# A change to a kernel

A Trainium2 kernel in raw Bass. Each change is traced through the code before it is run; then its result is given, and at the end why.

## The inputs

From the reference program:

~~~python
D_MODEL = 1024
BATCH = 1
SEQ = 256
DEPTH = 1
ATT_HEAD_DIM = 128
ATT_HEADS = 8
ATT_WIDTH = ATT_HEADS * ATT_HEAD_DIM
MOBA_BLOCK = 256
MOBA_TOPK = 3
MOBA_QCHUNK = 64
REL_BUCKETS = 32
REL_MAX_DIST = 2048
MLSTM_HEADS = 4
MLSTM_WIDTH = D_MODEL
MLSTM_HEAD_DIM = MLSTM_WIDTH // MLSTM_HEADS
MLSTM_CHUNK = 64
QKV_BLOCK = 4
CONV_WIDTH = 4
MIX_WIDTH = ATT_WIDTH + MLSTM_WIDTH
IN_COLS = 4 * ATT_WIDTH + 2 * MLSTM_WIDTH
RMS_EPS = 1e-6
LN_EPS = 1e-5
_first_inputs = first_inputs
_narrow_inputs = first_inputs
CHUNK = 64
Q_BLOCK = 128
HEAD_DIM = 64
N_DIFF_HEADS = 4
N_SB_HEADS = 8
DIFF_WIDTH = N_DIFF_HEADS * 2 * HEAD_DIM
SB_WIDTH = N_SB_HEADS * HEAD_DIM
MIX_WIDTH_2 = DIFF_WIDTH + SB_WIDTH
IN_WIDTH = 3 * MIX_WIDTH_2
D_FF = 4 * D_MODEL
ROPE_THETA = 10000.0
NORM_EPS = 1e-6
N_MOD = 6
DEPTH_3 = 2
MEM_LEN = 256
MEM_HEADS = 4
MEM_WIDTH = MEM_HEADS * HEAD_DIM
MIX_WIDTH_3 = D_MODEL
CONV_CH = MIX_WIDTH_3 - MEM_WIDTH
CONV_WIDTH_3 = 31
SWA_Q_HEADS = 12
WINDOW = 128
def setup_inputs(seed=0):
    out = dict(first_inputs(seed))
    for name, value in second_inputs(seed + 1).items():
        if name != "x":
            out[name + "_2"] = value
    for name, value in third_inputs(seed + 2).items():
        if name != "x":
            out[name + "_3"] = value
    return out
def setup_inputs(seed=0):
    import zlib
    import numpy as np
    out = dict(_drawn_inputs(seed))
    spreads = {}
    factors = {'mix_norm_g_2': 6.391,
     'lambda_q1_2': 3.499,
     'lambda_k1_2': 3.386,
     'lambda_k2_2': 3.326,
     'diff_subln_g_2': 3.196,
     'ffn_norm_g_2': 3.861,
     'mem_norm_g_3': 2.861,
     'mem_k_norm_g_3': 4.863,
     'cv_memq_norm_g_3': 5.591,
     'sw_k_norm_g_3': 2.979,
     'sw_memq_norm_g_3': 6.935}
    for name, (base, spread) in spreads.items():
        noise = np.random.default_rng([zlib.crc32(name.encode()), seed]).standard_normal(out[name].shape)
        drawn = base * np.exp(spread * noise) if base else spread * noise
        out[name] = jnp.asarray(drawn.astype(out[name].dtype))
    for name, factor in factors.items():
        out[name] = (out[name] * factor).astype(out[name].dtype)
    return out
~~~

## The kernel

This version passes the check below. Parts that the changes do not touch are left out, as marked.

~~~python
from contextlib import ExitStack
import numpy as np
import concourse.bass as bass
from concourse import mybir
F32 = mybir.dt.float32
F32R = mybir.dt.float32r
I32 = mybir.dt.int32
ALU = mybir.AluOpType
ACT = mybir.ActivationFunctionType
AX = mybir.AxisListType.X
P = 128
S = 256
NT = S // P
D = 1024
KC = D // P
HEADS1, DH1 = 8, 128
MH, MD = 4, 256
H64 = 64
NDIFF, NSB = 4, 8
FF2 = 4096
CONV, CONVW = 768, 31
CC = CONV // P
# ... lines 23 to 28 stand in the diff
FFD = 2816
NEXP, FFE = 8, 3584
EXTRA = (2 * S) // (P + 1)
NROUND = NEXP + EXTRA
RING = 7
PIECE = 2048
# ... lines 35 to 39 left out
ROUND_PIECES = [p for g in range(GROUPS + 1) for p in
# ... lines 41 to 44 left out
FFN = {"ff": ffn_order(("ff1",), "ff2", FF2 // 256), "dn": ffn_order(("gate", "up"), "down", FFD // 256)}
# ... lines 46 to 50 left out
SPLIT_SLOTS = 3
# ... lines 52 to 110 left out
    at, out, n = {}, [], 0
    parts = {k: parts[k] for k in EARLY + tuple(k for k in parts if k not in EARLY)}
    for k, a in parts.items():
        at[k] = (n, n + a.shape[1])
# ... lines 115 to 117 left out
class Signal:
    def __init__(self, name, sem, val, base):
        self.name, self.sem, self.val, self.base = name, sem, val, base
# ... lines 121 to 140 left out
    def sig(self, name, *key, by=1):
        self.n[name] = self.n.get(name, 0) + by
        self.seen[(name,) + key] = self.n[name]
        return Signal(name, self.sem(name), self.value(name, self.n[name]), self.n[name])
    def at(self, name, *key):
        v = self.known.seen[(name,) + key] if self.known else 1
        return self.sem(name), self.value(name, v)
# ... lines 148 to 150 left out
class Jobs:
# ... lines 152 to 155 left out
    def bank(self, *key):
        return self.number(*key) % 4
    def fill(self, pe, *key):
        n = self.n
        self.seen[key] = n
        self.n += 1
        if n >= 4:
            name = f"drained{n % 4}"
            pe.wait_ge(self.c.sem(name), self.c.value(name, n // 4))
        return n % 4
# ... lines 166 to 170 left out
    def full(self, *key):
        n = self.number(*key)
        name = f"filled{n % 4}"
        return self.c.sem(name), self.c.value(name, n // 4 + 1)
    def free(self, *key):
        n = self.number(*key)
        name = f"drained{n % 4}"
        self.c.n[name] = max(self.c.n.get(name, 0), n // 4 + 1)
        return Signal(name, self.c.sem(name), self.c.value(name, n // 4 + 1), n // 4 + 1)
    def emptied(self, *key):
        n = self.number(*key)
        name = f"drained{n % 4}"
        return self.c.sem(name), self.c.value(name, n // 4 + 1)
class Stream:
    def __init__(self, count, known=None):
        self.c, self.known, self.n, self.number, self.freed = count, known, 0, {}, {}
        self.slot, self.landing, self.halves = [0] * RING, {}, {}
    def free(self, key, signal):
        n = self.number[key]
        self.freed[n] = (signal.name, signal.base)
    def half_free(self, hp, signal):
        self.halves[hp] = (signal.name, signal.base)
    def half_wait(self, hp, ahead=0):
# ... lines 194 to 203 left out
    def ffn_used(self, stage, hp):
        name, v = self.known.halves[stage, hp] if self.known else ("ff_used", 1)
        return self.c.sem(name), v
    def place(self, key):
        return self.known.landing[key][0] if self.known else 0
    def landed(self, key, ahead=0):
# ... lines 210 to 212 left out
    def ready(self, key):
        s, v = self.known.landing[key] if self.known else (0, 16)
        return self.c.sem(f"landed{s}"), v
def program(nc, A, out, const_at, known=None, upto=9):
    c = Count(known[0] if known else None)
    J = Jobs(c, known[1] if known else None)
    W = Stream(c, known[2] if known else None)
    ctx = ExitStack()
    with ctx:
# ... lines 222 to 225 left out
        def sb(name, *shape, dt=F32):
            return ctx.enter_context(nc.sbuf_tensor(name, [P, *shape], dt))
        n_early, n_consts = max(const_at[k][1] for k in EARLY), max(b for _, b in const_at.values())
        consts = sb("consts", n_consts)
        def C(name, n=0):
            a, b = const_at[name]
            v = consts[:, a:b]
            return v.rearrange("p (a b) -> p a b", a=n) if n else v
        ident, ones = C("ident"), C("ones")
        with ExitStack() as phase:
            ring_r = phase.enter_context(nc.sbuf_tensor("ring_r", [P, RING, PIECE], F32R))
        ring = sb("ring", RING, PIECE)
        xres = sb("xres", NT, D)
        with ExitStack() as phase:
            nrm_r = phase.enter_context(nc.sbuf_tensor("nrm_r", [P, NT, D], F32R))
# ... lines 241 to 269 left out
        with ExitStack() as phase:
            def sa(name, *shape):
                return phase.enter_context(nc.sbuf_tensor(name, [P, *shape], F32))
# ... lines 273 to 276 left out
            hT = sa("hT", KC, S)
            junk = sa("junk", D)
        with ExitStack() as phase:
            def sp_(name, *shape, dt=F32R):
                return phase.enter_context(nc.sbuf_tensor(name, [P, *shape], dt))
            rows_hi_last = sp_("rows_hi_last", 2, D)
# ... lines 283 to 289 stand in the diff
            dT_lo = sp_("dT_lo", KC, S)
            probT_r = sp_("probT_r", 2, 512)
            dT_hi = sp_("dT_hi", KC, S)
            junk_r = sp_("junk_r", D)
        with ExitStack() as phase:
            def se(name, *shape, dt=F32):
                return phase.enter_context(nc.sbuf_tensor(name, [P, *shape], dt))
            w_hi, w_lo = se("w_hi", SPLITS, PIECE // 2, dt=F32R), se("w_lo", SPLITS, PIECE // 2, dt=F32R)
            with ExitStack() as inner:
                def sf(name, *shape, dt=F32R):
                    return inner.enter_context(nc.sbuf_tensor(name, [P, *shape], dt))
# ... lines 301 to 303 left out
        with ExitStack() as phase:
            def sm(name, *shape, dt=F32R):
                return phase.enter_context(nc.sbuf_tensor(name, [P, *shape], dt))
# ... lines 307 to 313 left out
        ps = [ctx.enter_context(nc.psum_tensor(f"bank{i}", [P, 512], F32)) for i in range(4)]
# ... lines 315 to 349 left out
        memkT, memv = U(15, 2, S), U(15, NT, 256, off=512)
        memx, memT = U(12, NT, D), U(12, KC, S)
        uT, cT = U(0, CC, S), U(2, CC, S)
        mqT, mq2 = U(4, 2, S), U(4, 512, off=512)
        sg3 = U(8, 4, 512)
        lnw = U(10, 2, S)
# ... lines 356 to 361 stand in the diff
        mix3 = U(13, 8, S)
        diag = U(12, DIAGS, P)
        ffa = {"ff": U(15, 2, 512), "dn": U(12, 2, 512)}
        hsq = U(7, 2, 512)
        rsw = U(11, 2, 512)
# ... lines 367 to 385 left out
        for g, group in enumerate(vgroups):
            r, loads = 0, []
            for name, n in group:
# ... lines 389 to 393 left out
                else:
                    first = 96 if g == 3 else 0
# ... lines 396 to 399 left out
        def vec(name, i=0):
            g, r = vat[name]
            if name == "cv_dw_w_3" and i >= 96:
                g, r, i = 3, 0, i - 96
            return vcol[:, g, r + i:r + i + 1]
# ... lines 405 to 408 left out
        def _(sp):
# ... lines 410 to 413 left out
            base = [None]
            def piece(key, *loads):
# ... lines 416 to 429 left out
                for dst, src in loads:
                    sp.dma_start(dst(ring[:, s, :]), src).then_inc(c.sem(f"landed{s}"), 16)
# ... lines 432 to 495 left out
            if upto >= 5:
                base[0], slot0 = W.n, list(W.slot)
                gate, up, down = (A[f"sw_we_{x}_3"].rearrange("a e (k p) n -> (a e) p k n", p=P) for x in ("gate", "up", "down"))
# ... lines 499 to 532 left out
        def _(pe):
# ... lines 534 to 547 left out
            def done(last, *key):
                s = J.filled(*key)
                last.then_inc(s.sem, 1)
                return s
            def free(keys, signal):
                for k in keys:
                    W.free(k, signal)
# ... lines 555 to 589 left out
            def cols_T(stage, name, col, cols=512, fresh=None):
                w, keys = chunks(name, col, cols)
                for q in range(cols // 256):
                    s = proj_T(stage, w, q * 256, col // 256 + q, fresh=None if q else fresh)
                free(keys, s)
# ... lines 595 to 602 left out
            def in_half(hp):
                g, half = hp // 4, hp % 4
# ... lines 605 to 610 left out
                hi, lo = (w[:, hp % SPLIT_SLOTS, :].rearrange("p (k n) -> p k n", k=2) for w in (d_hi, d_lo))
                for q in range(2):
                    for k in range(2):
                        kk = 2 * half + k
# ... lines 615 to 678 left out
            def head_rms(stage, *qs):
                for q in qs:
                    pe.wait_ge(*c.at("squares", stage, q))
                    b = J.fill(pe, stage, q)
                    done(mm(ps[b][:, :], C("half"), hsq[:, q % 2, :], start=True, stop=True), stage, q)
# ... lines 684 to 686 left out
                done(nc.tensor.transpose(ps[b][:, 0:r], vrows[g][0:r, :], ident[0:r, 0:r]), "vec", g)
# ... lines 688 to 814 left out
            def b1_out(k):
                first, last_ = k == B1_ORDER_OUT[0], k == B1_ORDER_OUT[-1]
                lo = ring_r[:, W.place(("w_out", k)), :].rearrange("p (k n) -> p k n", k=2)
                for t in range(NT):
                    for h in range(2):
                        for j in range(2):
# ... lines 821 to 824 left out
                            hi, cs = rows_hi[k][j], slice(h * 512, (h + 1) * 512)
# ... lines 826 to 957 left out
            def ffn(stage):
# ... lines 959 to 967 left out
                for p, (name, g) in enumerate(FFN[stage]):
# ... lines 969 to 973 left out
                    if rows:
                        if g == n - 1:
                            for x in range(2 * NT):
                                t, h = x // 2, x % 2
                                for half in range(2):
                                    hi, lo = split(2 * p + half)
# ... lines 980 to 988 left out
                        for half in range(2):
                            hp = 2 * p + half
                            hi, lo = split(hp)
# ... lines 992 to 998 left out
                    else:
                        for half in range(2):
                            hp = 2 * p + half
                            hi, lo = split(hp)
                            hi, lo = (w.rearrange("p (k n) -> p k n", k=4) for w in (hi, lo))
                            for k in range(4):
                                kk = 4 * half + k
                                if p == 0 and stage == "dn":
                                    pe.wait_ge(*c.at("h_split", "cvf", kk))
                                elif p == 0 and kk % 2 == 0:
                                    pe.wait_ge(*c.at("h_split", "ffn2", kk // 2))
# ... lines 1010 to 1052 left out
            def cm_out(i):
# ... lines 1054 to 1059 left out
                            last = mm(ps[b][m:m + 64, t * P:(t + 1) * P], memv[:, k, h * 64:(h + 1) * 64],
                                      probT[:, h % 2, (2 * t + k) * P:(2 * t + k + 1) * P], start=(k == 0), stop=(k == 1))
                done(last, "cmO", i)
            def conv_taps(k):
                for d in range(CONVW):
                    n = CONV_TAPS.index((k, d))
# ... lines 1066 to 1089 stand in the diff
            pe.wait_ge(*J.emptied("cvp", 2))
            conv_taps(4)
            cm_out(1)
            conv_taps(5)
            b = J.fill(pe, "cmean")
            for k in range(CC):
# ... lines 1096 to 1098 left out
            for i in range(2):
                pe.wait_ge(*J.emptied("cmO", i))
# ... lines 1101 to 1115 left out
            for k in range(3):
                lo = ring_r[:, W.place(("cv_out", k)), :].rearrange("p (k n) -> p k n", k=2)
                for t in range(NT):
                    for h in range(2):
                        for j in range(2):
# ... lines 1121 to 1124 left out
                            hi, cs = cv_hi[k][j], slice(h * 512, (h + 1) * 512)
# ... lines 1126 to 1128 left out
                        if k == 2 and t + h < 2:
                            last.then_inc(c.sig("sums", "cv", 2 * t + h).sem, 1)
# ... lines 1131 to 1307 left out
            with pe.Fori(0, n_rounds) as r:
# ... lines 1309 to 1318 left out
                def widen(key, weight, g):
                    b = J.fill(pe, key, g)
                    for q in range(4):
                        hp = 2 * ROUND_PIECES.index((weight, g, q // 2)) + q % 2
                        hi, lo = split(hp)
# ... lines 1324 to 1337 left out
                def narrow(g):
                    pe.wait_ge(*J.emptied("xt", g))
                    for k in range(4 * g, 4 * g + 4):
                        hp = 2 * ROUND_PIECES.index(("xdown", k // 2)) + k % 2
                        hi, lo = split(hp)
# ... lines 1343 to 1394 left out
        def _(act):
            def do(ins, s=None):
                s = s or c.sig("act_step")
                ins.then_inc(s.sem, 1)
                act.wait_ge(s.sem, s.val)
            def go(ins, s):
                ins.then_inc(s.sem, 1)
# ... lines 1402 to 1411 left out
            def copy(dst, key, cols=512, lo=0, rows=slice(0, P), func=ACT.Copy):
                act.wait_ge(*J.full(*key))
                do(f(dst, ps[J.bank(*key)][rows, lo:lo + cols], func), J.free(*key))
            def pair(buf, q):
                return buf[:, 2 * q:2 * q + 2, :].rearrange("p a b -> p (a b)")
# ... lines 1417 to 1430 left out
            def head_rms(stage, raws, q0=0):
                for q, raw in enumerate(raws, q0):
                    if q >= 2:
                        act.wait_ge(*J.full(stage, q - 2))
                    do(f(hsq[:, q % 2, :], raw, ACT.Square), c.sig("squares", stage, q))
                    act.wait_ge(*J.full(stage, q))
                    if q >= 2:
                        act.wait_ge(*c.at("head_normed", stage, q - 2))
                    do(f(rsw[:, q % 2, :], ps[J.bank(stage, q)][:, :], ACT.Sqrt, scale=1.0 / H64, bias=C("eps")[:, 0:1]),
                       J.free(stage, q))
# ... lines 1441 to 1493 left out
            def rows_high(k):
# ... lines 1495 to 1499 left out
                elif n >= 2:
                    if n == len(B1_ORDER_OUT) - 1:
                        act.wait_ge(*J.full("b1S", HEADS1 - 1))
# ... lines 1503 to 1530 left out
            def gains(stage, gain):
                for q in (1, 3):
                    act.wait_ge(*J.full(stage, q))
                    for j in range(2):
                        k = 2 * q + j
                        do(f(hT[:, k, :], ps[J.bank(stage, q)][:, j * S:(j + 1) * S], ACT.Copy, scale=gain(k)), J.free(stage, q) if j else None)
            def high_gains(stage, gain, shift=None, hi=hT_hi):
                def take(q):
                    act.wait_ge(*J.full(stage, q))
# ... lines 1540 to 1554 left out
            def split_high(upto):
                for hp in range(split_at[0], upto):
                    key = SPLIT_KEYS[hp // 2]
                    if hp % 2 == 0:
                        act.wait_ge(*W.ready(key))
# ... lines 1560 to 1650 left out
            act.wait_ge(*J.full("ddO", NDIFF - 1))
            def high_parts(stage):
                at_ = [0]
                def high(upto):
                    for hp in range(at_[0], min(upto, 2 * len(FFN[stage]))):
                        key = W.ffn_key(stage, hp // 2)
                        if hp % 2 == 0:
                            act.wait_ge(*W.ready(key))
                        if hp >= SPLITS:
                            act.wait_ge(*W.ffn_used(stage, hp - SPLITS))
# ... lines 1661 to 1664 left out
            def ffn(stage, high, name_in, func):
                for p, (name, g) in enumerate(FFN[stage]):
                    high(2 * p + SPLITS + 1)
                    if name == name_in:
                        if g >= 2:
                            act.wait_ge(*c.at("f_ready", stage, g - 2))
                        copy(ffa[stage][:, g % 2, :], (name, g), func=func)
            high = high_parts("ff")
            high(SPLITS)
# ... lines 1674 to 1688 stand in the diff
                    do(f(logit[:, h, t * S:(t + 1) * S], ps[J.bank("cmS", h)][:, t * S:(t + 1) * S], ACT.Exp, scale=H64 ** -0.5,
                         bias=smx[:, h, t:t + 1], accum_out=smx[:, h, 2 + t:3 + t]), J.free("cmS", h) if t else None)
            def memory(stage):
                for i in range(MEMH + 3):
                    if i < MEMH:
                        exps(stage, i, T512, i % 4)
                    if 2 <= i < MEMH + 2:
                        probs_T(stage, i - 2, T512, stage + "O")
                    if i >= 3:
                        m, h = 64 * ((i - 3) % 2), i - 3
                        copy(mix3[m:m + 64, 6 + h // 2, :], (stage + "O", h), S, rows=slice(m, m + 64))
            def taps(first, end):
                for n in range(first, end):
                    if n >= DIAGS:
                        act.wait_ge(*c.at("tap_used", n - DIAGS))
                    k, d = CONV_TAPS[n]
                    col = vec("cv_dw_w_3", CC * (CONVW - 1 - d) + k)
                    go(f(diag[:, n % DIAGS, :], ident, ACT.Copy, scale=col), c.sig("tap_ready", n))
            def gate(g):
                key = ("cvp", 3 + g)
                act.wait_ge(*J.full(*key))
# ... lines 1710 to 1736 stand in the diff
            for k in range(CC):
                act.wait_ge(*c.at("centred", k))
                do(f(sq3[:, k, :], cT[:, k, :], ACT.Square), c.sig("cvar_in", k))
            cv_high(2)
            act.wait_ge(*J.full("cvar"))
            do(f(lnw[:, 1, :], ps[J.bank("cvar")][:, 0:S], ACT.Sqrt, scale=1.0 / CONV, bias=C("eps")[:, 1:2]), J.free("cvar"))
# ... lines 1743 to 1752 left out
            for q in range(KC // 2):
                act.wait_ge(*J.full("cvf", q))
# ... lines 1755 to 1761 left out
            def sw_take(key, n, *parts):
                act.wait_ge(*J.full(*key))
                x = ps[J.bank(*key)]
                if n == 4:
                    act.wait_ge(*J.full("swr", 0))
# ... lines 1767 to 1769 left out
            def sw_root(g):
                act.wait_ge(*J.full("swr", g))
# ... lines 1772 to 1783 left out
            for i in range(SW_PAIRS + SM_PAIRS + 2):
# ... lines 1785 to 1804 left out
                if i >= 2:
                    if i >= 4:
                        act.wait_ge(*J.full("aO", i - 4))
# ... lines 1808 to 1812 left out
            for hp in range(AHEAD):
                if hp % 2 == 0:
                    act.wait_ge(*W.ready(ROUND_PIECES[hp // 2]))
# ... lines 1816 to 1825 left out
            for q in range(2):
                act.wait_ge(*J.full("hgfirst", q))
# ... lines 1828 to 1830 left out
            with act.Fori(0, n_rounds) as r:
# ... lines 1832 to 1849 left out
                def act_high(g):
                    act.wait_ge(*J.full("xt", g))
# ... lines 1852 to 1859 left out
                for g in range(GROUPS):
                    first = 2 * ROUND_PIECES.index(("xgate", g, 0))
# ... lines 1862 to 1870 left out
                for q in range(2):
                    act.wait_ge(*J.full("hgnext", q))
# ... lines 1873 to 1884 left out
        def _(dve):
            v = nc.vector
            def do(ins, s=None):
                s = s or c.sig("vec_step")
                ins.then_inc(s.sem, 1)
                dve.wait_ge(s.sem, s.val)
# ... lines 1891 to 1894 left out
            def bank(*key):
                dve.wait_ge(*J.full(*key))
                return ps[J.bank(*key)]
            def pair(buf, q):
                return buf[:, 2 * q:2 * q + 2, :].rearrange("p a b -> p (a b)")
# ... lines 1900 to 1911 left out
            def gains(stage, gain, shift=None, n=KC, dst=hT, k0=0, every=1):
                for q in range(0, n // 2, every):
                    b = bank(stage, q)
                    for j in range(2):
                        k = 2 * q + j
                        do(v.tensor_scalar(dst[:, k0 + k, :], b[:, j * S:(j + 1) * S], gain(k), shift(k) if shift else None,
                                           ALU.mult, ALU.add if shift else ALU.bypass), J.free(stage, q) if j else None)
# ... lines 1919 to 1923 left out
                    do(v.tensor_scalar(x, b[:, 0:n], scale, None, ALU.mult), J.free(stage + "S", i))
                else:
                    do(v.scalar_tensor_tensor(x, b[:, 0:n], scale, bias, ALU.mult, ALU.add), J.free(stage + "S", i))
# ... lines 1927 to 1941 left out
            def head_normed(stage, raws, gain, q0=0):
                for q, raw in enumerate(raws, q0):
                    dve.wait_ge(*J.emptied(stage, q))
                    do(v.reciprocal(rsw[:, q % 2, :], rsw[:, q % 2, :]))
                    do(v.scalar_tensor_tensor(raw, raw, gain[q - q0], rsw[:, q % 2, :], ALU.mult, ALU.mult),
                       c.sig("head_normed", stage, q))
# ... lines 1948 to 1961 left out
            def scale_x(stage, t, h):
                r = st[:, 4 * NORMS.index(stage) + 2 + t:4 * NORMS.index(stage) + 3 + t]
                cs = slice(h * 512, (h + 1) * 512)
# ... lines 1965 to 1998 left out
            def low_parts(stage):
                at_ = [0]
                def low(upto):
# ... lines 2002 to 2050 left out
            def ada(*places):
                ga, ra = vat["ada_b_2"]
                for g in (ADA[x] for x in places):
                    b, part, half = bank("ada", g), g // 2, g % 2
# ... lines 2055 to 2090 left out
            go = c.sig("gates_in")
# ... lines 2092 to 2156 left out
            def rows_low(k):
                for j in range(2):
                    dve.wait_ge(*c.at("rows_high", k, j))
                    x, cs = W.place(("w_out", k)), slice(j * D, (j + 1) * D)
# ... lines 2161 to 2192 left out
            def split_low(upto):
                for hp in range(split_at[0], upto):
                    key = SPLIT_KEYS[hp // 2]
                    dve.wait_ge(*c.at("d_hi", hp))
                    lo, s = (hp % 2) * (PIECE // 2), c.sig("d_lo", hp)
                    v.tensor_tensor(d_lo[:, hp % SPLIT_SLOTS, :], ring[:, W.place(key), lo:lo + PIECE // 2],
                                    d_hi[:, hp % SPLIT_SLOTS, :].bitcast(F32), ALU.subtract).then_inc(s.sem, 1)
# ... lines 2200 to 2203 left out
            def post1(t, h):
# ... lines 2205 to 2207 left out
                cs = slice(h * 512, (h + 1) * 512)
# ... lines 2209 to 2230 left out
            def stick_logs(i):
                z, sp_, lb = sz[i % 3], sx[i % 3], sl[i % 3]
# ... lines 2233 to 2277 left out
            for hp in range(n_halves):
# ... lines 2279 to 2298 left out
                if hp == 15:
                    dve.wait_ge(*J.full("sbo", 1))
# ... lines 2301 to 2308 left out
                if hp == 19:
                    stick_mask(3)
                    dve.wait_ge(*J.full("sbo", 5))
# ... lines 2312 to 2316 left out
                if hp == 22:
                    dve.wait_ge(*J.full("sbo", NSB - 1))
# ... lines 2319 to 2331 left out
            low = low_parts("ff")
# ... lines 2333 to 2340 left out
            for p, (name, g) in enumerate(FFN["ff"]):
                low(2 * p + SPLITS + 1)
                if name == "ff1":
                    x = ffa["ff"][:, g % 2, :]
                    dve.wait_ge(*J.emptied("ff1", g))
                    do(v.tensor_tensor(x, x, x, ALU.mult))
                    f_split("ff", g)
                    if g == 8 and upto >= 3:
                        dve.wait_ge(c.sem("mem_in"), 16)
                        norm("mem", memx)
                    if g == 12 and upto >= 3:
                        gains("mem", lambda k: vec("mem_norm_g_3", k), dst=memT)
            add = add_sums("ff", "final2", ("ff_used", "ff", 2 * len(FFN["ff"]) - 1), gf)
# ... lines 2354 to 2359 stand in the diff
            dve.wait_ge(c.sem("final_gain_in"), 16)
            invert("final2", 0)
            final2(0, 0)
            final2(0, 1)
            add(1, 1)
            invert("final2", 1)
            final2(1, 0)
            invert("cv", 0)
            scale_x("cv", 0, 0)
            final2(1, 1)
            scale_x("cv", 0, 1)
            invert("cv", 1)
            scale_x("cv", 1, 0)
# ... lines 2373 to 2380 stand in the diff
                for j in range(2):
                    do(v.scalar_tensor_tensor(uT[:, 2 * g + j, :], b[:, j * S:(j + 1) * S], vec("cv_b_glu_3", 2 * g + j),
                                              sg3[:, g, j * S:(j + 1) * S], ALU.add, ALU.mult), J.free("cvp", g) if j else None)
            def conv_first(k):
                v.tensor_scalar(cT[:, k, :], uT[:, k, :], vec("cv_dw_w_3", CC * (CONVW - 1) + k), vec("cv_dw_b_3", k), ALU.mult, ALU.add)\
                    .then_inc(c.sig("conv_step", k, 0).sem, 1)
            def conv_tap(k, y, d, after):
                dve.wait_ge(*c.at("conv_step", *after))
                s = c.sig("conv_step", k, d)
                v.scalar_tensor_tensor(y[:, d:S], uT[:, k, 0:S - d], vec("cv_dw_w_3", CC * (CONVW - 1 - d) + k), y[:, d:S],
                                       ALU.mult, ALU.add).then_inc(s.sem, 1)
            def conv_two(ks, d0, d1):
                for d in range(d0, d1):
                    for k in ks:
                        if d == 0:
                            conv_first(k)
                        else:
                            conv_tap(k, cT[:, k, :], d, (k, d - 1))
            def conv_ready(ks):
                for k in ks:
                    dve.wait_ge(*c.at("conv_step", k, CONVW - 1))
                    do(v.tensor_copy(xtr[:, 6, k:k + 1], ones[:, 0:1]), c.sig("cmean_in", k))
            def cm_max(h):
                do(v.tensor_reduce(smx[:, h, 0:2], bank("cmS", h)[:, :].rearrange("p (a b) -> p a b", a=2), AX, ALU.max, negate=True))
                do(v.tensor_scalar(smx[:, h, 0:2], smx[:, h, 0:2], H64 ** -0.5, None, ALU.mult), c.sig("cm_max", h))
            def cm_probs(h):
                dve.wait_ge(*J.emptied("cmS", h))
                do(v.reciprocal(smx[:, h, 4:6], smx[:, h, 2:4]))
                for t in range(NT):
# ... lines 2410 to 2432 stand in the diff
            def memory(stage, between=lambda i: None):
                for i in range(MEMH + 1):
                    if i < MEMH:
                        logits(stage, i, T512, i % 4, H64 ** -0.5, None)
                    between(i)
                    if i >= 1:
                        probs(stage, i - 1, T512, (i - 1) % 4)
            def cv_low(k):
                for j in range(2):
                    dve.wait_ge(*c.at("cv_high", k, j))
                    x, cs = W.place(("cv_out", k)), slice(j * D, (j + 1) * D)
# ... lines 2444 to 2447 left out
            for k in CONV_PE:
                dve.wait_ge(*c.at("tap_used", (k - 3) * CONVW - 1))
                do(v.tensor_scalar(cT[:, k, :], acc[k - 4][:, 0:S], vec("cv_dw_b_3", k), None, ALU.add), c.sig("cmean_in", k))
            do(v.tensor_scalar(lnw[:, 0, :], bank("cmean")[:, 0:S], 1.0 / CONV, None, ALU.mult), J.free("cmean"))
            for k in range(CC):
                v.tensor_tensor(cT[:, k, :], cT[:, k, :], lnw[:, 0, :], ALU.subtract).then_inc(c.sig("centred", k).sem, 1)
# ... lines 2454 to 2461 left out
            low = low_parts("dn")
            low(SPLITS)
            norm_x("cvf", add_sums("cv", "cvf", ("piece_used", "cv", 2)), late=True)
            for q in range(KC // 2):
                dve.wait_ge(*c.at("h_high", "cvf", q))
                for j in range(2):
                    k = 2 * q + j
                    s = c.sig("h_split", "cvf", k)
                    v.scalar_tensor_tensor(hT_lo[:, k, :], ps[J.bank("cvf", q)][:, j * S:(j + 1) * S], vec("cv_ffn_norm_g_3", k),
                                           hT_hi[:, k, :].bitcast(F32), ALU.mult, ALU.subtract).then_inc(s.sem, 1)
                do(v.tensor_copy(xtr[:, 6, 4:5], ones[:, 0:1]), J.free("cvf", q))
            for p, (name, g) in enumerate(FFN["dn"]):
                low(2 * p + SPLITS + 1)
                if name == "up":
                    x, b = ffa["dn"][:, g % 2, :], bank("up", g)
                    dve.wait_ge(*J.emptied("gate", g))
# ... lines 2478 to 2505 left out
            for i in range(SW_PAIRS + SM_PAIRS + 3):
# ... lines 2507 to 2539 left out
                if i == SW_PAIRS + SM_PAIRS + 1:
                    for hp in range(AHEAD):
                        dve.wait_ge(*c.at("hi_ready", "first", hp))
                        s, lo = W.place(ROUND_PIECES[hp // 2]), (hp % 2) * (PIECE // 2)
                        v.tensor_tensor(x_lo[:, hp, :], ring[:, s, lo:lo + PIECE // 2],
                                        x_hi[:, hp, :].bitcast(F32), ALU.subtract).then_inc(c.sig("lo_ready", "first", hp).sem, 1)
# ... lines 2546 to 2554 left out
            dve.wait_ge(*J.full("moe", 3))
# ... lines 2556 to 2623 left out
            with dve.Fori(0, n_rounds) as r:
                c.enter(r)
                at_, next_ = [AHEAD], [0]
                def low(upto, at_=at_):
                    for hp in range(at_[0], upto):
                        dve.wait_ge(*c.at("hi_ready", hp))
                        s, lo = W.place(ROUND_PIECES[hp // 2]), (hp % 2) * (PIECE // 2)
                        v.tensor_tensor(x_lo[:, hp % MSLOTS, :], ring[:, s, lo:lo + PIECE // 2],
                                        x_hi[:, hp % MSLOTS, :].bitcast(F32), ALU.subtract).then_inc(c.sig("lo_ready", hp).sem, 1)
# ... lines 2633 to 2638 left out
                for g in range(GROUPS):
                    first = 2 * ROUND_PIECES.index(("xgate", g, 0))
# ... lines 2641 to 2663 left out
            for h in range(2):
                dve.wait_ge(*c.at("ey_high_end", h))
                cs = slice(h * 512, (h + 1) * 512)
# ... lines 2667 to 2676 left out
        def _(pool):
            g = nc.gpsimd
            def do(ins, s=None):
                s = s or c.sig("pool_step")
                ins.then_inc(s.sem, 1)
                pool.wait_ge(s.sem, s.val)
# ... lines 2683 to 2691 left out
            pool.wait_ge(*J.emptied("vec", 3))
# ... lines 2693 to 2697 left out
            pool.wait_ge(*J.full("ada", ADA[9]))
# ... lines 2699 to 2703 left out
            for x in range(2):
                pool.wait_ge(*c.at("squares_v", "subln", x))
                rstd(("subln", x), st[:, 44 + 4 * x:48 + 4 * x], st[:, 52 + 4 * x:56 + 4 * x], 4, P)
            if upto >= 3:
                pool.wait_ge(*c.at("normed", "ffn2", 3))
                pool.dma_start(memx, A["mem_3"].rearrange("a (t p) d -> p (a t) d", p=P)).then_inc(c.sem("mem_in"), 16)
# ... lines 2710 to 2715 stand in the diff
            pool.dma_start(wide[:, :], everywhere(A["sw_ffn_norm_g_3"], D)).then_inc(c.sem("moe_gain_in"), 16)
            for x in (*swk_rows, *memk_rows):
                do(g.memset(x, 0.0), c.sig("rows_cleared") if x is swk_rows[1] else None)
            for x in range(2):
                for y in range(2):
                    rows = slice(H64 * y, H64 * (y + 1))
                    do(g.tensor_copy(memk_rows[x][rows, y, :], memkT[rows, x, :]), c.sig("memory_rows") if x + y == 2 else None)
            pool.wait_ge(c.sem("late_in"), 16)
            for h in range(SWAH):
                do(g.tensor_scalar(swbias[h], C("reach"), -(2.0 ** (-8.0 * (h + 1) / SWAH)) * H64 ** 0.5, 0.0, ALU.mult, ALU.add),
# ... lines 2726 to 2732 left out
            pool.dma_start(xrows[0:S, :].rearrange("(t p) d -> p t d", p=P), xres[:, :, :]).then_inc(c.sig("rows_added", "first", by=16).sem, 16)
# ... lines 2734 to 2736 left out
            pool.wait_ge(*c.at("rows_added", "first"))
            pool.wait_ge(*c.at("rounds_ready"))
            n_rounds = pool.value_load(ridi[0:1, 15:16], min_val=NEXP, max_val=NROUND)
            with pool.Fori(0, n_rounds) as r:
# ... lines 2741 to 2743 left out
                g.indirect_dma_start(xrows, bass.IndirectOffsetOnAxis(ap=rowo[:, 0:1], axis=0), ey[:, :], None, compute_op=ALU.add)\
                    .then_inc(c.sig("rows_added", by=16).sem, 16)
                pool.wait_ge(*c.at("rows_named"))
                pool.sem_inc(c.sem("rows_asked"), 1)
                g.indirect_dma_start(nrm[:, 0, :], None, hrows, bass.IndirectOffsetOnAxis(ap=rowi[:, 0:1], axis=0))\
                    .then_inc(c.sig("rows_in", by=16).sem, 16)
# ... lines 2750 to 2763 left out
def build(core, inputs, upto=9):
    table, const_at = constants()
    known = None
    for _ in range(2):
# ... lines 2768 to 2771 left out
        for name, a in arrays.items():
            A[name] = nc.dram_tensor(f"in_{name}", a.shape, F32, kind="ExternalInput").ap()
# ... lines 2774 to 2782 left out
~~~

## The check

Each version is built for the chip and then run in the instruction-level simulator with its race detector on. The run must end, and the outputs must be finite and agree with the reference within bounds. A version can fail by a data race, a semaphore race, a deadlock, NaN or inf, wrong values, a read of memory that it has not written, or a refusal by the build. The simulator fills memory that was never written with NaN and refuses most reads of bytes that still belong to an earlier tile.

## Change 1, to the kernel above

~~~diff
--- before.py
+++ after.py
@@ -23,6 +23,7 @@
 CONV_PE = (4, 5)
 CONV_TAPS = [(k, d) for k in CONV_PE for d in range(CONVW)]
 DIAGS = 16
+CVW_SLOTS, CVW_OWN, CVW_DMA = 5, 6, 3
 CV_COLS = (768, 0, 1536, 1024, 256, 1280, 512)
 MEMH = 4
 SWAH, SWAKV = 12, 4
@@ -283,7 +284,8 @@
             mix1_lo = sp_("mix1_lo", 16, S)
             d_lo = sp_("d_lo", SPLIT_SLOTS, PIECE // 2)
             rows_hi_odd = sp_("rows_hi_odd", D)
-            sp_("units_10_and_11", 2 * 1024, dt=F32)
+            unit_10 = sp_("unit_10", 1024)
+            sp_("unit_11", 1024, dt=F32)
             mix1_hi = mix3_low = sp_("mix1_hi", 8, S)
             sp_("units_14_and_15", 2 * 1024, dt=F32)
             d_hi = sp_("d_hi", SPLIT_SLOTS, PIECE // 2)
@@ -356,6 +358,10 @@
         over_h = dT_hi[:, :, :].rearrange("p (a b) n -> p a (b n)", a=2)
         over_p = probT_r[:, :, :].rearrange("p a b -> p (a b)")
         cv_hi = {0: (d_hi[:, 0, :], d_hi[:, 1, :]), 1: (d_hi[:, 2, :], over_p), 2: (over_h[:, 0, :], over_h[:, 1, :])}
+        cvx_hi = dT_hi
+        cvx_lo = nrm_r[:, :, :].rearrange("p a (b n) -> p (a b) n", n=S)
+        cvw_hi = [d_hi[:, x, :] for x in range(3)] + [x.rearrange("p a b -> p (a b)") for x in (mix1_lo[:, 12:16, :], mix3_low[:, 4:8, :])]
+        cvw_lo = [d_lo[:, 0, :], unit_10[:, :], junk_r[:, :]]
         mix3_hi = [dT_lo[:, k, :] for k in range(CC)]
         mix3_lo = [dT_lo[:, 6 + k, :] for k in range(2)] + [mix3_low[:, k, :] for k in range(4)]
         sq3 = U(5, CC, S)
@@ -1066,24 +1072,51 @@
                     pe.wait_ge(*c.at("tap_ready", n))
                     mm(acc[k - 4][:, d:S], diag[:, n % DIAGS, :], uT[:, k, 0:S - d], start=(d == 0), stop=(d == CONVW - 1))\
                         .then_inc(c.sig("tap_used", n).sem, 1)
-            cols_T("cvp", "cv_in", CONV, 256, fresh="cv")
+            def cv_project(col, fresh=False):
+                n, b = CV_COLS.index(col), J.fill(pe, "cvp", col // 256)
+                place = W.place(("cv_in", col, 0))
+                for half in range(2):
+                    hp = 2 * n + half
+                    hi = cvw_hi[hp % CVW_SLOTS].rearrange("p (k n) -> p k n", k=4)
+                    if hp < CVW_OWN:
+                        pe.wait_ge(*c.at("cvw_low", hp))
+                        low = ring_r[:, place, half * (PIECE // 2):(half + 1) * (PIECE // 2)]
+                    else:
+                        pe.wait_ge(*c.at(f"cvw_added{hp % CVW_DMA}", hp))
+                        low = cvw_lo[hp % CVW_DMA]
+                    low = low.rearrange("p (k n) -> p k n", k=4)
+                    for k in range(4):
+                        kk = 4 * half + k
+                        if fresh and kk % 2 == 0:
+                            pe.wait_ge(*J.emptied("cv", kk // 2))
+                        for j in range(2):
+                            o, cs = ps[b][:, j * S:(j + 1) * S], slice(j * P, (j + 1) * P)
+                            mm(o, hi[:, k, cs], cvx_hi[:, kk, :], start=(kk + j == 0), stop=False)
+                            mm(o, hi[:, k, cs], cvx_lo[:, kk, :], start=False, stop=False)
+                            last = mm(o, low[:, k, cs], cvx_hi[:, kk, :], start=False, stop=(kk == KC - 1 and j == 1))
+                    s = done(last, "cvp", col // 256) if half else c.sig("cvw_used", hp)
+                    if half == 0:
+                        last.then_inc(s.sem, 1)
+                    W.halves["cvw", hp] = (s.name, s.base)
+                free([("cv_in", col, 0)], s)
+            cv_project(CONV, fresh=True)
+            cv_project(0)
             head_rms("memk2", 0)
-            cols_T("cvp", "cv_in", 0, 256)
-            cols_T("cvp", "cv_in", 2 * CONV, 256)
-            cols_T("cvp", "cv_in", CONV + 256, 256)
+            cv_project(2 * CONV)
+            cv_project(CONV + 256)
             head_rms("cvq2", 1)
-            cols_T("cvp", "cv_in", 256, 256)
+            cv_project(256)
             pe.wait_ge(*c.at("head_normed", "memk2", 0))
             pe.wait_ge(*J.emptied("memv"))
             pe.wait_ge(*c.at("head_normed", "cvq2", 1))
             cm_scores(0)
             cm_scores(1)
-            cols_T("cvp", "cv_in", CONV + 512, 256)
+            cv_project(CONV + 512)
             cm_turn(0)
             cm_turn(1)
             cm_scores(2)
             cm_scores(3)
-            cols_T("cvp", "cv_in", 512, 256)
+            cv_project(512)
             cm_out(0)
             cm_turn(2)
             cm_turn(3)
@@ -1674,15 +1707,36 @@
             do(f(st[:, 62:63], st[:, 63:64], ACT.Sqrt))
             roots("ffn2", 0, 1)
             high_gains("ffn2", lambda k: modc[:, 24 + k:25 + k], lambda k: modc[:, 16 + k:17 + k])
+            def cvw_high(first, end):
+                for hp in range(first, end):
+                    key, lo = ("cv_in", CV_COLS[hp // 2], 0), (hp % 2) * (PIECE // 2)
+                    if hp == 0:
+                        act.wait_ge(*W.ffn_used("ff", 2 * FFN["ff"].index(("ff1", FF2 // 256 - 1)) + 1))
+                    if hp % 2 == 0:
+                        act.wait_ge(*W.ready(key))
+                    if hp >= CVW_SLOTS:
+                        act.wait_ge(*W.ffn_used("cvw", hp - CVW_SLOTS))
+                    go(f(cvw_hi[hp % CVW_SLOTS], ring[:, W.place(key), lo:lo + PIECE // 2], ACT.Copy), c.sig("cvw_high", hp))
+                    if hp >= CVW_OWN:
+                        if hp >= CVW_OWN + CVW_DMA:
+                            act.wait_ge(*W.ffn_used("cvw", hp - CVW_DMA))
+                        act.wait_ge(*c.at("cvw_high", hp))
+                        go(f(cvw_lo[hp % CVW_DMA], cvw_hi[hp % CVW_SLOTS].bitcast(F32), ACT.Copy, scale=-1.0), c.sig("cvw_minus", hp))
             ffn("ff", high, "ff1", ACT.Relu)
             if upto < 3:
                 return
+            cvw_high(0, 3)
             roots("final2", 0, 1)
             roots("cv", 0, 1)
             copy(pair(memkT, 0), ("memk", 0))
             copy(memv[:, :, :].rearrange("p a b -> p (a b)"), ("memv",))
-            gains("cv", lambda k: vec("cv_attn_norm_g_3", k))
-            head_rms("memk2", [pair(memkT, 0)])
+            for q in range(KC // 2):
+                act.wait_ge(*J.full("cv", q))
+                for j in range(2):
+                    k = 2 * q + j
+                    do(f(cvx_hi[:, k, :], ps[J.bank("cv", q)][:, j * S:(j + 1) * S], ACT.Copy, scale=vec("cv_attn_norm_g_3", k)),
+                       c.sig("cvx_high", q) if j else None)
+            cvw_high(3, CVW_OWN)
             def cm_exps(h):
                 act.wait_ge(*c.at("cm_max", h))
                 for t in range(NT):
@@ -1710,27 +1764,43 @@
                 for j in range(2):
                     do(f(sg3[:, g, j * S:(j + 1) * S], ps[J.bank(*key)][:, j * S:(j + 1) * S], ACT.Sigmoid,
                          bias=vec("cv_b_glu_3", CC + 2 * g + j)), J.free(*key) if j else None)
-            taps(0, DIAGS)
+            do(f(hsq[:, 0, :], pair(memkT, 0), ACT.Square), c.sig("squares", "memk2", 0))
             gate(0)
+            cvw_high(6, 8)
+            act.wait_ge(*J.full("memk2", 0))
+            do(f(rsw[:, 0, :], ps[J.bank("memk2", 0)][:, :], ACT.Sqrt, scale=1.0 / H64, bias=C("eps")[:, 0:1]), J.free("memk2", 0))
+            cvw_high(8, 9)
             copy(pair(mqT, 0), ("cvp", 6))
-            head_rms("cvq2", [pair(mqT, 0)], 1)
+            do(f(hsq[:, 1, :], pair(mqT, 0), ACT.Square), c.sig("squares", "cvq2", 1))
+            cvw_high(9, 10)
+            act.wait_ge(*J.full("cvq2", 1))
+            do(f(rsw[:, 1, :], ps[J.bank("cvq2", 1)][:, :], ACT.Sqrt, scale=1.0 / H64, bias=C("eps")[:, 0:1]), J.free("cvq2", 1))
+            cvw_high(10, 12)
             gate(1)
+            cvw_high(12, 13)
             cm_exps(0)
             cm_exps(1)
-            gate(2)
+            cvw_high(13, 14)
             copy(probT[:, 0, :], ("cmT", 0))
             copy(probT[:, 1, :], ("cmT", 1))
+            gate(2)
             cm_exps(2)
             cm_exps(3)
+            taps(0, 4)
             copy(mix3[:, 6, :], ("cmO", 0), S)
             copy(probT[:, 0, :], ("cmT", 2))
             copy(probT[:, 1, :], ("cmT", 3))
+            taps(4, CONVW)
+            copy(mix3[:, 7, :], ("cmO", 1), S)
             def cv_high(k):
                 act.wait_ge(*W.ready(("cv_out", k)))
+                if k == 0:
+                    act.wait_ge(*W.ffn_used("cvw", 2 * len(CV_COLS) - 1))
                 for j in range(2):
                     go(f(cv_hi[k][j], ring[:, W.place(("cv_out", k)), j * D:(j + 1) * D], ACT.Copy), c.sig("cv_high", k, j))
             taps(DIAGS, CONVW)
             copy(mix3[:, 7, :], ("cmO", 1), S)
+            taps(CONVW, len(CONV_TAPS))
             taps(CONVW, len(CONV_TAPS))
             cv_high(0)
             cv_high(1)
@@ -2354,6 +2424,13 @@
             def final2(t, h):
                 x, r = xres[:, t, h * 512:(h + 1) * 512], st[:, 4 * NORMS.index("final2") + 2 + t:4 * NORMS.index("final2") + 3 + t]
                 do(v.scalar_tensor_tensor(x, x, r, wide[:, h * 512:(h + 1) * 512], ALU.mult, ALU.mult), c.sig("x_part", "cv", 2 * t + h))
+            def cvw_own(first, end):
+                for hp in range(first, end):
+                    dve.wait_ge(*c.at("cvw_high", hp))
+                    x, cs = W.place(("cv_in", CV_COLS[hp // 2], 0)), slice((hp % 2) * (PIECE // 2), (hp % 2 + 1) * (PIECE // 2))
+                    v.tensor_tensor(ring_r[:, x, cs], ring[:, x, cs], cvw_hi[hp % CVW_SLOTS].bitcast(F32), ALU.subtract)\
+                        .then_inc(c.sig("cvw_low", hp).sem, 1)
+            cvw_own(0, 3)
             add(0, 0)
             add(0, 1)
             add(1, 0)
@@ -2373,8 +2450,14 @@
             scale_x("cv", 1, 1)
             if upto < 3:
                 return
-            gains("cv", lambda k: vec("cv_attn_norm_g_3", k), every=2)
-            head_normed("memk2", [pair(memkT, 0)], [vec("mem_k_norm_g_3")])
+            dve.wait_ge(*J.full("cv", KC // 2 - 1))
+            for q in range(KC // 2):
+                dve.wait_ge(*c.at("cvx_high", q))
+                for j in range(2):
+                    k = 2 * q + j
+                    do(v.scalar_tensor_tensor(cvx_lo[:, k, :], ps[J.bank("cv", q)][:, j * S:(j + 1) * S], vec("cv_attn_norm_g_3", k),
+                                              cvx_hi[:, k, :].bitcast(F32), ALU.mult, ALU.subtract), J.free("cv", q) if j else None)
+            cvw_own(3, CVW_OWN)
             def glu(g):
                 b = bank("cvp", g)
                 dve.wait_ge(*J.emptied("cvp", 3 + g))
@@ -2410,23 +2493,24 @@
                     x = logit[:, h, t * S:(t + 1) * S]
                     do(v.tensor_scalar(x, x, smx[:, h, 4 + t:5 + t], None, ALU.mult), c.sig("cm_probs", h) if t else None)
             glu(0)
+            head_normed("memk2", [pair(memkT, 0)], [vec("mem_k_norm_g_3")])
             conv_two((0, 1), 0, 11)
             head_normed("cvq2", [pair(mqT, 0)], [vec("cv_memq_norm_g_3")], 1)
-            conv_two((0, 1), 11, 15)
+            conv_two((0, 1), 11, 13)
             cm_max(0)
             cm_max(1)
             glu(1)
-            conv_two((0, 1), 15, 20)
+            conv_two((0, 1), 13, 15)
             cm_probs(0)
             cm_probs(1)
-            conv_two((0, 1), 20, 23)
+            conv_two((0, 1), 15, 18)
             cm_max(2)
             cm_max(3)
-            conv_two((0, 1), 23, 26)
+            conv_two((0, 1), 18, 21)
             cm_probs(2)
             cm_probs(3)
             glu(2)
-            conv_two((0, 1), 26, CONVW)
+            conv_two((0, 1), 21, CONVW)
             conv_ready((0, 1))
             conv_two((2, 3), 0, CONVW)
             conv_ready((2, 3))
@@ -2710,6 +2794,11 @@
                 norm("mem")
             if upto < 3:
                 return
+            for hp in range(CVW_OWN, 2 * len(CV_COLS)):
+                pool.wait_ge(*c.at("cvw_minus", hp))
+                place, cs = W.place(("cv_in", CV_COLS[hp // 2], 0)), slice((hp % 2) * (PIECE // 2), (hp % 2 + 1) * (PIECE // 2))
+                pool.dma_start(cvw_lo[hp % CVW_DMA], ring[:, place, cs], accum_op=ALU.add)\
+                    .then_inc(c.sig(f"cvw_added{hp % CVW_DMA}", hp, by=16).sem, 16)
             if upto < 4:
                 return
             pool.wait_ge(*c.at("normed", "sw", 3))
~~~

### Trace

1. The hunks, in order.
- Constants `CVW_SLOTS, CVW_OWN, CVW_DMA = 5, 6, 3`.
- An SBUF placeholder of 2048 floats becomes `unit_10` (F32R, 1024) plus a 1024-float placeholder.
- New views: `cvx_hi` on `dT_hi`, `cvx_lo` on `nrm_r`, five `cvw_hi` slots, three `cvw_lo` slots.
- PE: seven `cols_T("cvp", ...)` calls become `cv_project`, with waits on `cvw_low` and `cvw_added*` and new increments `cvw_used`.
- ACT: `cvw_high` is added, the "cv" gains become `cvx_high`, the two `head_rms` calls are opened out, and the `taps` calls are moved and added.
- DVE: `cvw_own`, the low parts in `cvx_lo`, moved `head_normed("memk2")`, new `conv_two` limits.
- Pool: eight accumulating DMAs, hp 6 to 13.

2. Space and shapes. The placeholder was 2 x 1024 floats, and `unit_10` plus `unit_11` is the same size. `cvx_lo` is NT x D = 2048 floats as 8 x 256, and each `cvw_hi` slot holds 1024 floats (`mix1_lo[:, 12:16, :]` is 4 x 256). The layout does not grow.

3. Do the `cv_project` matmuls form proper groups? `start=(kk + j == 0)` is true once, for kk=0, j=0, on bank b. The skill page "PSUM — Partial Sum Buffer" says that flag clears the bits over the whole bank, so j=1 finds clear bits and overwrites its own columns 256..511, and later matmuls add. The stop is on kk=7, j=1, the last matmul. This closes.

4. Is `cvx_lo` written while PE still transposes from `nrm`? DVE first executes `dve.wait_ge(*J.full("cv", KC // 2 - 1))`. The fourth transpose group is then complete, and the TensorE page says matmuls complete in program order. The old rows are finished with. Each q also waits for `cvx_high`, so the subtracted high part exists. This closes.

5. Slot reuse in `cvw_hi`. Hp 5 goes to slot 0 behind `W.ffn_used("cvw", 0)`, and hp 13 goes to slot 3 behind used 8. For `cvw_lo`, hp 6, 7, 8 take buffers 0, 1, 2, and hp 9 waits for used 6. Hp 13 waits for used 10. The Pool DMA waits for `cvw_minus`, and PE waits for a separate `cvw_added{hp % 3}` semaphore. A buffer's next DMA follows the PE use of the previous one, through ACT, so two in-flight DMAs never share one semaphore. An accumulating DMA on the Pool queue is legal by the DMA page.

6. Does that chain stall? ACT reaches `cvw_high(9, 10)` after `copy(pair(mqT, 0), ("cvp", 6))`, and needs used 6. Used 6 comes from `cv_project(CONV + 256)`. The banks cycle by four: cvp3, cvp0, memk2, cvp6, then cvp4 on cvp3's bank, drained by `gate(0)`. That project can run once hp 6's DMA has landed, and hp 6 was prepared by `cvw_high(6, 8)`. `cvw_high(13, 14)` needs used 10 from `cv_project(CONV + 512)`. That comes after cm_scores 0 and 1, whose banks are those of cvp6 and cvp4, drained by then. Its own bank is cvq2's, also drained. No cycle appears here.

7. Do the `diag` slots clash with `cvw_hi[4]`? `diag` is `U(12, DIAGS, P)`, 2048 floats over units 12 and 13. `mix3_low[:, 4:8, :]` is the second half of `mix1_hi`, which is unit 13 and so diag slots 8 to 15. Slot 4 carries hp 4 and hp 9. `taps(0, 4)` touches slots 0 to 3 only. `taps(4, CONVW)` comes after copying ("cmT", 3), which PE produces after `cv_project(512)`, so hp 9 has long been read. This closes.

8. Now the ACT order after the `cmT` copies. The new text, with the unchanged lines, reads: `taps(0, 4)`; copy cmO 0; copies of cmT 2 and 3; `taps(4, CONVW)`; `copy(mix3[:, 7, :], ("cmO", 1), S)`; definition of `cv_high`; `taps(DIAGS, CONVW)`; the same copy of cmO 1 again; `taps(CONVW, len(CONV_TAPS))` twice. CONVW is 31 and there are 62 taps. Taps 16 to 30 are therefore issued twice, and so are 31 to 61.

9. What does a repeated tap do to the counts? `c.sig("tap_ready", n)` executes `self.n[name] = ... + by` and `self.seen[(name,) + key] = self.n[name]`, so the last call for a key wins.
- First pass over n = 0..30: values 1..31.
- Second pass over n = 16..30: values 32..46, replacing 17..31 in `seen`.
- n = 31..61: values 47..77, then 78..108 on the repeat.
`at` reads `self.known.seen`, the finished table of the first build pass. PE's `pe.wait_ge(*c.at("tap_ready", n))` thus asks for 1..16 at n = 0..15, for 32 at n = 16, and for 78 at n = 31. The body of `value` is left out. These taps lie outside any `Fori`, and it would have to map equal counts apart to matter.

10. Can PE get 32 at n = 16? ACT in `taps(4, CONVW)` waits for `tap_used` n - 16 from n = 16 on. The highest is n = 30, needing tap 14, and PE supplies taps 0 to 15. ACT therefore finishes the first run with `tap_ready` at 31. The next ACT instruction is the copy, which begins `act.wait_ge(*J.full("cmO", 1))`.

11. Who fills cmO 1? The PE text is `conv_taps(4)`, `cm_out(1)`, `conv_taps(5)`, and `cm_out(1)` ends with `done(last, "cmO", i)`. PE executes its stream in order and stands inside `conv_taps(4)` at n = 16, waiting for `tap_ready` >= 32. The increment to 32 belongs to the first trip of `taps(DIAGS, CONVW)`, which follows the ACT copy. PE waits for ACT and ACT waits for PE. The cycle is closed on every schedule.

12. Could an earlier PE job satisfy the copy's wait? `full` asks for `filled{n % 4}` at `n // 4 + 1`, where n is cmO 1's own job number, and earlier jobs in that bank give smaller values. It cannot pass early.

13. DVE adds no way out. For k in `CONV_PE` it waits for `tap_used` of taps 30 and 61, so it cannot get past those waits. The rewriting of `diag` by repeated taps would be a race hazard as well, but it lies beyond the point where ACT has stopped.

14. Weighing. Groups, slot reuse, DMA semaphores and the shared unit 13 all closed on printed lines. The repeated `taps` calls do not: PE needs the 32nd `tap_ready` before `cm_out(1)`, and ACT needs `cm_out(1)` before the 32nd. This is certain on every schedule and precedes the possible overwrite of `diag`. The forecast is a deadlock.

Verdict before the run: it deadlocks (chance of passing: 2 in 100).

### Result

The version deadlocked.

~~~text
DeadlockException: Deadlock detected!
simulate(): machine quiescent with 46 timeline(s) still parked — deadlock:
  core 0 I-12278: parked on SemWait { wait: SyncWait { sync_type: semaphore, id: 221, ant_name: Some("cv_high"), wait_mode: sem_ge_imm, wait_value: Some(1), wait_reg: None }, receive_overhead_ns: 7 }
  core 0 I-13684: parked on SemWait { wait: SyncWait { sync_type: semaphore, id: 143, ant_name: Some("normed"), wait_mode: sem_ge_imm, wait_value: Some(24), wait_reg: None }, receive_overhead_ns: 8 }
  core 0 I-326: parked on SemWait { wait: SyncWait { sync_type: semaphore, id: 116, ant_name: Some("piece_used"), wait_mode: sem_ge_imm, wait_value: Some(13), wait_reg: None }, receive_overhead_ns: 0 }
  core 0 I-4739: parked on SemWait { wait: SyncWait { sync_type: semaphore, id: 166, ant_name: Some("tap_ready"), wait_mode: sem_ge_imm, wait_value: Some(32), wait_reg: None }, receive_overhead_ns: 29 }
[cut]
~~~

## Trying a fix

Steps 8 to 11 found it. The printed `tap_ready` wait for 32 is PE's at tap 16, inside `conv_taps(4)`, renumbered by the second `taps` run. The `cv_high` wait for 1 is likely DVE's, downstream; the rest is cut. Each tap must be issued once, and cmO 1 copied once.

~~~diff
--- before.py
+++ after.py
@@ -1799,7 +1799,4 @@
                 for j in range(2):
                     go(f(cv_hi[k][j], ring[:, W.place(("cv_out", k)), j * D:(j + 1) * D], ACT.Copy), c.sig("cv_high", k, j))
-            taps(DIAGS, CONVW)
-            copy(mix3[:, 7, :], ("cmO", 1), S)
-            taps(CONVW, len(CONV_TAPS))
             taps(CONVW, len(CONV_TAPS))
             cv_high(0)
~~~

ACT now issues taps 0 to 3, 4 to 30 and 31 to 61 once each, so PE asks for 17 at tap 16, which ACT supplies before its copy of cmO 1. The second `drained` increment for that bank goes too. The remaining risk is a fault after tap 16 that the deadlock hid, in `cv_high` over the reused buffers or the values. Those reuses follow printed waits, so a pass is likely. Chance of passing: 85 in 100.

The patched version passed the check.

The run confirms that single tap runs and one copy of cmO 1 end the deadlock, and that nothing the deadlock hid fails in the simulator; the patched version was not run on a chip. The patch cures the fault and gives up no part of the change and no overlap. Cutting the first run to `taps(4, DIAGS)` and dropping the first copy and one last run would issue the same order.

## Why change 1 failed

The deciding rule comes from the code: `self.seen[(name,) + key] = self.n[name]` keeps the last count of a key, so a wait built from it asks for the last signal given under that key. Before the change, `taps(0, DIAGS)`, `taps(DIAGS, CONVW)` and `taps(CONVW, len(CONV_TAPS))` split the taps without overlap, and the one copy of cmO 1 followed tap 30.

A chip would hang too, because the same waits cannot be met; the Trainium skill's page on debugging hangs names unsatisfiable semaphore waits as a cause.

The trace in hindsight. The forecast of a deadlock was right. Steps 8 to 11 decided it and hold. Step 9 rested on the left-out body of `value`; the message shows that 32 reaches the wait unchanged. Step 4 rested partly on left-out transposes, and the pass of the patched version only makes its ordering likely. Step 13 is wrong to call the rewriting of `diag` a race hazard, and step 14 repeats it as a possible overwrite: PE waits for the last write of each tap, a write of tap n waits for `tap_used` of tap n - 16, and between its two writes of taps 16 to 30 ACT waits for its own copy of cmO 1. What lay behind the first cycle was a second one: in the first of the two runs over taps 31 to 61, ACT needs `tap_used` of tap 31 before it writes tap 47, and PE uses tap 31 only after the 78th `tap_ready`, which comes from the second run. The slot, bank and DMA chains of steps 5 to 7 stand unchanged in the patched version, as far as the simulator shows.

To carry over. When calls that signal under a key are moved within a stream, list every call left in its final order and check that no key is signalled again unless its waiter is meant to wait for the last signal; a repeated key raises the value its waiter needs, here past an instruction that depends on that waiter.
